# A change to a kernel

A Trainium2 kernel in raw Bass. Each change is traced through the code before it is run; then its result is given, and at the end why.

## The inputs

From the reference program:

~~~python
D_MODEL = 1024
BATCH = 1
SEQ = 128
DEPTH = 1
DEC_BATCH = 1
DEC_SEQ = 256
PAST_LEN = 128
GRID_W = 64
POOL_WIDTH = 512
POOL_GROUPS = 4
POOL_GROUP_DIM = POOL_WIDTH // POOL_GROUPS
POOL_WINDOWS = (2, 4, 8, 16)
MLSTM_HEADS = 4
MLSTM_HEAD_DIM = 128
MLSTM_WIDTH = MLSTM_HEADS * MLSTM_HEAD_DIM
MIX_WIDTH = POOL_WIDTH + MLSTM_WIDTH
N_DIR = 2
GATE_COLS = N_DIR * 2 * MLSTM_HEADS
IN_COLS = POOL_WIDTH + 4 * MLSTM_WIDTH + GATE_COLS
CHUNK = 64
N_EXPERTS = 64
TOP_K = 6
N_EXPERT_GROUPS = 8
TOPK_GROUPS = 4
EXPERT_DIM = 256
SHARED_DIM = 256
ROUTED_SCALE = 2.5
N_MOD = 6
EPS = 1e-6
kernel_name = "hybrid_pool_mlstm_moe_flow_step"
_drawn_inputs = setup_inputs
def setup_inputs(seed: int = 0) -> dict:
    key = jax.random.key(seed)
    ks = jax.random.split(key, 26)
    D = D_MODEL
    H, Dh = MLSTM_HEADS, MLSTM_HEAD_DIM
    def nrm(k, shape, s):
        return jax.random.normal(k, shape, jnp.float32) * s
    def gain(k):
        return 1.0 + nrm(k, (DEPTH, D), 0.05)
    b_i = nrm(ks[0], (DEPTH, N_DIR, 1, H), 0.1)
    b_f = 3.0 + 3.0 * jax.random.uniform(ks[1], (DEPTH, N_DIR, 1, H), jnp.float32)
    return {
        "x_prompt": nrm(ks[2], (BATCH, SEQ, D), 1.0),
        "x_sample": nrm(ks[3], (DEC_BATCH, DEC_SEQ, D), 1.0),
        "state_C": nrm(ks[4], (DEC_BATCH, DEPTH, N_DIR, H, Dh, Dh), 0.3),
        "state_n": nrm(ks[5], (DEC_BATCH, DEPTH, N_DIR, H, Dh), 0.3),
        "state_m": nrm(ks[6], (DEC_BATCH, DEPTH, N_DIR, H), 1.0),
        "c": nrm(ks[7], (DEC_BATCH, D), 1.0),
        "c_ctx": nrm(ks[8], (D,), 1.0),
        "w_ada": nrm(ks[9], (DEPTH, D, N_MOD * D), 0.5 * D ** -0.5),
        "b_ada": nrm(ks[10], (DEPTH, N_MOD * D), 0.1),
        "g_pre_mix": gain(ks[11]),
        "w_in": nrm(ks[12], (DEPTH, D, IN_COLS), D ** -0.5),
        "b_gate": jnp.concatenate([b_i, b_f], axis=2),
        "w_pool": nrm(ks[13], (DEPTH, POOL_GROUPS, POOL_GROUP_DIM, POOL_GROUP_DIM), POOL_GROUP_DIM ** -0.5),
        "pool_scale": 1.0 + nrm(ks[14], (DEPTH, POOL_WIDTH), 0.1),
        "w_out": nrm(ks[15], (DEPTH, MIX_WIDTH, D), MIX_WIDTH ** -0.5),
        "g_post_mix": gain(ks[16]),
        "g_pre_ffn": gain(ks[17]),
        "w_router": nrm(ks[18], (DEPTH, D, N_EXPERTS), D ** -0.5),
        "b_router": nrm(ks[19], (DEPTH, N_EXPERTS), 0.01),
        "w_expert_gu": nrm(ks[20], (DEPTH, N_EXPERTS, D, 2 * EXPERT_DIM), D ** -0.5),
        "w_expert_down": nrm(ks[21], (DEPTH, N_EXPERTS, EXPERT_DIM, D), EXPERT_DIM ** -0.5),
        "w_shared_gu": nrm(ks[22], (DEPTH, D, 2 * SHARED_DIM), D ** -0.5),
        "w_shared_down": nrm(ks[23], (DEPTH, SHARED_DIM, D), SHARED_DIM ** -0.5),
        "g_post_ffn": gain(ks[24]),
    }
def setup_inputs(seed=0):
    import zlib
    import numpy as np
    out = dict(_drawn_inputs(seed))
    spreads = {}
    factors = {'g_post_ffn': 4.048}
    for name, (base, spread) in spreads.items():
        noise = np.random.default_rng([zlib.crc32(name.encode()), seed]).standard_normal(out[name].shape)
        drawn = base * np.exp(spread * noise) if base else spread * noise
        out[name] = __import__('jax').numpy.asarray(drawn.astype(out[name].dtype))
    for name, factor in factors.items():
        out[name] = (out[name] * factor).astype(out[name].dtype)
    return out
~~~

## The kernel

This version passes the check below. Parts that the changes do not touch are left out, as marked.

~~~python
from contextlib import ExitStack
import numpy as np
import concourse.bass as bass
from concourse import mybir
P = 128
D = 1024
NC = D // P
T_CTX, T_LAT = 128, 256
T = T_CTX + T_LAT
NT = T // P
GRID_W = 64
WINDOWS = (2, 4, 8, 16)
H = 4
DH = 128
DV = DH + 1
MW = H * DH
# ... lines 17 to 36 left out
ROUNDS = -(-(T - BLOCK) // CAP)
# ... lines 38 to 95 left out
    slot, use, counts, refill, nxt = list(range(SLOTS)), [0] * SLOTS, [1] * SLOTS, [], SLOTS
# ... lines 97 to 120 left out
C_IDENT = 0
# ... lines 122 to 150 left out
def pool_constants():
    c = np.zeros((P, len(WINDOWS), T_CTX + 2 * T_LAT), np.float32)
    for g, w in enumerate(WINDOWS):
        c[:, g, 0:T_CTX] = (box(T_CTX, w) - np.eye(T_CTX)).T
        lat = (np.kron(box(T_LAT // GRID_W, w), box(GRID_W, w)) - np.eye(T_LAT)).T
        c[:, g, T_CTX:] = lat.reshape(2, P, T_LAT).transpose(1, 0, 2).reshape(P, 2 * T_LAT)
    return c.reshape(P, -1)
class Chain:
    def __init__(self, engine, semaphore, count=0):
        self.engine, self.semaphore, self.count = engine, semaphore, count
    def add(self, instruction):
        instruction.then_inc(self.semaphore, 1)
        self.count = self.count + 1
    def wait(self):
        self.engine.wait_ge(self.semaphore, self.count)
# ... lines 166 to 168 left out
def build_layer(nc, t_in, t_out):
    with ExitStack() as ctx:
        cursor = [(nc.sbuf_base + 31) // 32 * 32]
        def at(name, shape, offset, dt=F32):
            return nc.alloc_sbuf_tensor_at(name, shape, dt, offset=offset)
# ... lines 174 to 185 left out
        w_gu, w_dn, w_lo, tail = [], [], [], []
        for s in range(PSLOTS):
            w_lo.append(at(f"w_lo{s}", [P, NC, 2 * F], cursor[0], F32R))
            w_gu.append(place(f"w_gu{s}", [P, NC, 2 * F]))
# ... lines 190 to 196 left out
        index = at("index", [P, ROUNDS, NE], cursor[0] + 7680)
# ... lines 198 to 205 left out
        w_hi = [at(f"w_hi{k}", [P, NC // 2, MW], tail[k], F32R) for k in range(2)]
# ... lines 207 to 231 left out
        BC = region(24576)
        Z = region(49152)
        w_gu.append(at("w_gu4", [P, NC, 2 * F], Z + 24576))
        w_dn.append(at("w_dn4", [P, 2, D], Z + 40960))
        assert cursor[0] <= nc.sbuf_usable_end, (cursor[0], nc.sbuf_usable_end)
        ident = const[:, C_IDENT:C_IDENT + P]
# ... lines 238 to 246 left out
        g_t = at("g_t", [36, T], BC + 3072)
        g_b = at("g_b", [36, T], BC + 4608)
        g_u = at("g_u", [36, T], BC + 6144)
# ... lines 250 to 259 left out
        wgs = at("wgs", [P, NC, 32], BC + 16384)
        e_t = [at("e0", [P, 4, P], BC + 15104), at("e1", [P, 4, P], BC + 17152)]
# ... lines 262 to 268 stand in the diff
        act_s = at("act_s", [P, 2, P], BC + 16384)
        actT_s = at("actT_s", [P, 2, P], BC + 17408)
# ... lines 271 to 283 left out
        poolm = at("poolm", [P, len(WINDOWS), T_CTX + 2 * T_LAT], Z + 32832)
        c0n = at("c0n", [P, 2 * H, DV], Z + 43072)
        gT = at("gT", [P, 3, NT, 2 * H], Z + 47200)
# ... lines 287 to 294 stand in the diff
        ada_acc = {5: at("ada_acc5", [P, 2, 512], Z + 4096),
                   6: at("ada_acc6", [P, 2, 512], BC + 10240), 7: at("ada_acc7", [P, 2, 512], Z),
# ... lines 297 to 333 left out
        psum = ctx.enter_context(nc.psum_tensor("psum", [P, 8 * 512], F32))
        def bank(b, a=0, z=512):
            return psum[:, 512 * b + a:512 * b + z]
# ... lines 337 to 349 left out
        mod_ready, modT_done, modT_ready = sem("mod_ready"), sem("modT_done"), sem("modT_ready")
        mod_a_ready, h1_act, h1_dve = sem("mod_a_ready"), sem("h1_act"), sem("h1_dve")
        gates_done, z_done, z_act = sem("gates_done"), sem("z_done"), sem("z_act")
        gate_part_ready = sem("gate_part_ready")
        abs_ready, soft_ready, scans_ready, w_ready, nat_ready = (
            sem("abs_ready"), sem("soft_ready"), sem("scans_ready"), sem("w_ready"), sem("nat_ready"))
        gT_done, gT_ready, em_ready, ktok_done, ktok_ready = (
            sem("gT_done"), sem("gT_ready"), sem("em_ready"), sem("ktok_done"), sem("ktok_ready"))
        w_lo_last = sem("w_lo_last")
        w_hi_ready, w_lo_ready, half_used = sem("w_hi_ready"), sem("w_lo_ready"), sem("half_used")
        th_ready, tl_ready, mhi_ready = sem("th_ready"), sem("tl_ready"), sem("mhi_ready")
# ... lines 361 to 397 left out
        def rows_to_dram(engine, m, first, end, semaphore):
            engine.dma_start(mod_dram[m, first:end, :].rearrange("i (j x) -> j i x", j=4), modrow[m:m + 97:32, first:end, :])\
                .then_inc(semaphore, 16)
        def row_from_dram(engine, dst, m, first, semaphore):
            engine.dma_start(dst, mod_dram[m:m + 1, first:first + 2, :].rearrange("m i x -> m (i x)").broadcast_to([P, D]))\
# ... lines 403 to 411 left out
        order = ["a0", "a2", "q", "a1", "a3", "a4", "a5", "k", "v", "a6", "a7", "o", "u", "a8", "a9",
                 "w0", "w1", "a10", "a11", "s"]
        chunk = {name: i for i, name in enumerate(order)}
# ... lines 415 to 435 left out
        by_act = [n for n, (w, _) in enumerate(z_units) if w in "qkvou"]
        ends = {n: w for n, (w, _) in enumerate(z_units) if n + 1 == len(z_units) or z_units[n + 1][0] != w}
        def wait_chunk(engine, name):
            engine.wait_ge(gu_used[chunk[name] % PSLOTS], chunk[name] // PSLOTS + 1)
        def wait_unit(engine, n):
            if n in ends:
                wait_chunk(engine, ends[n])
            else:
# ... lines 444 to 450 stand in the diff
        SPLIT = [(w, half) for w in ("q", "k", "v", "o", "u", "w0", "w1") for half in range(2)]
        PARTS = ((0, 2), (2, 4), (4, 6), (6, 8))
        ON_ACT = (3, 7)
        def half_free(engine, k):
            if k >= 2:
                w, half = SPLIT[k - 2]
                if half == 0:
# ... lines 458 to 470 stand in the diff
            s = chunk["w1"] % PSLOTS
            engine.wait_ge(w_hi_ready, LAST_HALF + 1)
            engine.tensor_tensor(w_lo[s][:, first:end, :], w_gu[s][:, first:end, :],
                                 w_hi[1][:, first - 4:end - 4, :].bitcast(F32), ALU.subtract).then_inc(semaphore, 1)
# ... lines 475 to 480 left out
        MAXIMA = ((slice(0, 32), slice(0, T), slice(0, T)),
                  (slice(32, 36), slice(0, T_CTX), slice(T_CTX - 1, None, -1)),
                  (slice(32, 36), slice(T_CTX, T), slice(T - 1, T_CTX - 1, -1)))
        def natural(d, tile):
            if d == 0:
                return slice(P * tile, P * tile + P)
            first = T_CTX - 1 if tile == 0 else T - 1 - P * (tile - 1)
            last = first - P
            return slice(first, last if last >= 0 else None, -1)
# ... lines 490 to 514 left out
        HALF = (slice(0, NC // 2), slice(NC // 2, NC))
# ... lines 516 to 540 left out
        def columns_of(b, c):
            first = unit[b][c, 0]
            steps = [unit[b][c, g] - first for g in (1, 2)]
            assert all(unit[b][c, g] == first + sum(d for n, d in enumerate(steps) if g >> n & 1)
# ... lines 545 to 547 left out
            at_bit = [slice(None) if 1 << (4 - n) in steps else first >> (4 - n) & 1 for n in range(5)]
# ... lines 549 to 554 left out
        def _(sp):
# ... lines 556 to 569 left out
            for turn, name in enumerate(issued):
# ... lines 571 to 574 left out
                if name == "q" and "q" in issued[turn + 1:]:
                    sp.dma_start(w_gu[s][:, 0:NC // 2, :], chunk_source(name)[:, 0:NC // 2, :]).then_inc(q_in, 16)
                    continue
                if name == "q":
                    sp.dma_start(w_gu[s][:, NC // 2:NC, :], chunk_source(name)[:, NC // 2:NC, :]).then_inc(gu_in[s], 16)
                    continue
                sp.dma_start(w_gu[s][:, :, :], chunk_source(name)).then_inc(gu_in[s], 16)
                if name == "a6":
                    constants_of_mixer()
                if name == "s":
                    wait_chunk(sp, "w1")
                    sp.dma_start(w_dn[s][:, :, :], w_sdn).then_inc(dn_in[s], 16)
            for e in (0, 1, 2, 4, 3):
# ... lines 588 to 595 left out
                for h in HALF:
                    sp.dma_start(w_gu[e][:, h, :], w_egu[e, :, h, :]).then_inc(gu_half(e, h), 16)
# ... lines 598 to 600 left out
            for k in range(GROUPS):
# ... lines 602 to 606 left out
                for half, h in enumerate(HALF):
                    for n, e in chosen_e.items():
# ... lines 609 to 615 left out
                        if not halved(n):
                            if half == 0:
                                sp.wait_ge(gu_used[s], pre(s) + 2 * (USE_OF[n]))
                                sp.dma_start(w_gu[s][:, :, :], w_egu[bass.ds(e, 1)].rearrange("e p c n -> p (e c) n"))\
# ... lines 620 to 623 left out
                        sp.dma_start(w_gu[s][:, h, :], src.rearrange("e p c n -> p (e c) n"))\
# ... lines 625 to 629 left out
                if ending:
                    for n, e in chosen_e.items():
                        s = SLOT_OF[n]
                        fourth = w_egu[bass.ds(e, 1), :, 3 * NC // 4:NC, :]
                        sp.dma_start(w_gu[s][:, 3 * NC // 4:NC, :], fourth.rearrange("e p c n -> p (e c) n"))\
# ... lines 635 to 658 left out
            def over_pair(jj, q):
                for half in range(2):
# ... lines 661 to 663 left out
                    sp.dma_start(w_gu[s][:, :, :], w_egu[bass.ds(e, 1)].rearrange("e p c n -> p (e c) n"))\
# ... lines 665 to 686 left out
            for n in range(2):
                cols = slice(512 * n, 512 * (n + 1))
# ... lines 689 to 693 left out
        def _(a):
            own = Chain(a, act_own)
            a.wait_ge(zeroed, 1)
            for m, name in enumerate(("c_ctx", "c")):
# ... lines 698 to 708 left out
            def high(k):
                w, half = SPLIT[k]
# ... lines 711 to 716 left out
                a.activation(w_hi[half][:, :, :], w_gu[i % PSLOTS][:, 4 * half:4 * half + 4, :], ACT.Copy)\
                    .then_inc(w_hi_ready, 1)
            high(0)
            def shifted(c):
                for m, (lo, hi) in enumerate(((0, T_CTX), (T_CTX, T))):
                    a.activation(hT[:, c, lo:hi], psum[:, T * c + lo:T * c + hi], ACT.Identity,
                                 bias=modT[:, 0, c, m:m + 1], scale=modT[:, 1, c, m:m + 1]).then_inc(h1_act, 1)
            def high_tokens(first, end):
                here = [c for c in range(end) if c in ON_ACT]
                a.wait_ge(h1_dve, 2 * (end - len(here)))
                if here:
                    a.wait_ge(h1_act, 2 * len(here))
                a.activation(tT_hi[first // 4][:, first % 4:end - 4 * (first // 4), :], hT[:, first:end, :], ACT.Copy)\
                    .then_inc(th_ready, 1)
# ... lines 731 to 741 left out
            def z_evac(n):
                w, i = z_units[n]
                wait_unit(a, n)
                if w == "q":
                    a.activation(qT[:, i, :], bank(z_bank(n), 0, T), ACT.Copy).then_inc(z_act, 1)
                elif w == "k":
                    a.activation(kT[:, i, :], bank(z_bank(n), 0, T), ACT.Copy, scale=DH ** -0.5).then_inc(z_act, 1)
                elif w == "u":
                    a.activation(u_tok[:, i, :], bank(z_bank(n)), ACT.Copy).then_inc(z_act, 1)
                elif w == "v":
                    a.activation(v1[:, i, :, 0:DH], bank(z_bank(n)).rearrange("p (h e) -> p h e", h=H), ACT.Copy).then_inc(z_act, 1)
                else:
                    a.activation(o_tok[:, i, :], bank(z_bank(n)), ACT.Sigmoid).then_inc(z_act, 1)
            high(2)
            own.link(a.activation(sum_sq2[:, 0:1], eps, ACT.Exp))
# ... lines 757 to 768 stand in the diff
            a.wait_ge(mod_a_ready, 2)
            for m in range(2):
# ... lines 771 to 773 left out
            for n in range(4, 8):
                z_evac(n)
            high(5)
            high(6)
# ... lines 778 to 784 stand in the diff
            high(8)
            for n in range(11, 14):
                z_evac(n)
# ... lines 788 to 793 left out
            for n in range(14, 17):
                z_evac(n)
            high(11)
            def high_pool():
                a.wait_ge(yp_ready, 3)
                a.activation(tT_hi[0][:, :, :], hT[:, 0:4, :], ACT.Copy).then_inc(th_ready, 1)
            def numerators(n):
# ... lines 801 to 805 left out
                for i in range(1, NT):
                    a.activation(nd[n % 2][:, i, :], bank(7, DV * (i - 1), DV * i), ACT.Copy,
                                 scale=gT[:, 2, i, row:row + 1]).then_inc(nd_ready, 1)
                a.activation(c0n[:, row, :], bank(7, 2 * DV, 3 * DV), ACT.Copy).then_inc(c_ready, 1)
            def exponentials(n):
# ... lines 811 to 814 left out
                a.activation(kw[n % 2][:, :], k_tok[:, DH * h:DH * (h + 1)], ACT.Copy,
                             scale=gT[:, 2, 0, row:row + 1]).then_inc(kw_ready, 1)
# ... lines 817 to 819 left out
                for b, (ks, qs) in enumerate(blocks(d)):
                    src = em[d][:, qs, :] if ks == qs else bank(4 + d, P * qs, P * qs + P)
                    ins = a.activation(e_t[n % 2][:, b, :], src, ACT.Exp, bias=gT[:, 0, ks, row:row + 1])
# ... lines 823 to 839 left out
            def norm_mix(i):
                if i < NT - 1:
                    a.wait_ge(wo_done, i + 1)
                else:
                    wait_chunk(a, "w1")
# ... lines 845 to 1010 left out
        def _(v):
# ... lines 1012 to 1018 left out
            own.link(v.memset(sel[:, :, :], 0.0))
            for m in range(2):
# ... lines 1021 to 1026 stand in the diff
            own.link(v.reciprocal(rstd, sum_sq))
            for i in range(NT):
                v.tensor_scalar(xn[:, i, :], x[:, i, :], rstd[:, i:i + 1], None, ALU.mult).then_inc(xn_ready, 1)
            v.wait_ge(const_in, 16)
            v.tensor_copy(ident_r[:, :], const[0:36, C_IDENT:C_IDENT + 36]).then_inc(mx_ready, 1)
            own.link(v.tensor_reduce(gate_row[:, :], ident.rearrange("p (j r) -> p r j", j=4), AX.X, ALU.add))
# ... lines 1033 to 1035 left out
            def ada_evac(i):
                if i == 0:
                    v.wait_ge(rows_in, 16 * 8)
                if i in ada_acc:
                    v.wait_ge(ada_summed, i - 4)
                    v.tensor_tensor(modrow[:, i, :], ada_out(i), modrow[:, i, :], ALU.add)                        .then_inc(mod_ready, 1)
                    return
                wait_chunk(v, f"a{max(i, 2 + i % 2)}")
                v.tensor_tensor(modrow[:, i, :], ada_direct(i), modrow[:, i, :], ALU.add)\
                    .then_inc(mod_ready, 1)
# ... lines 1046 to 1048 left out
            def modulation(half):
                ada_evac(half)
                ada_evac(2 + half)
                v.wait_ge(mod_ready, 2 * half + 2)
# ... lines 1053 to 1059 left out
            def shifted(c):
                if c + 1 in ON_ACT:
                    v.wait_ge(h1_act, 2 * ON_ACT.index(c + 1) + 2)
                for m, (lo, hi) in enumerate(((0, T_CTX), (T_CTX, T))):
                    v.tensor_scalar(hT[:, c, lo:hi], psum[:, T * c + lo:T * c + hi], modT[:, 1, c, m:m + 1],
                                    modT[:, 0, c, m:m + 1], ALU.mult, ALU.add).then_inc(h1_dve, 1)
            def low_tokens(n):
                first, end = PARTS[n]
                v.wait_ge(th_ready, n + 1)
                if first >= 4:
                    v.wait_ge(gates_done, 1)
                v.tensor_tensor(tT_lo[:, first:end, :], hT[:, first:end, :],
                                tT_hi[first // 4][:, first % 4:end - 4 * (first // 4), :].bitcast(F32), ALU.subtract)\
# ... lines 1073 to 1079 left out
            def ada_sums(i, c_first=0, c_end=NC):
                n = chunk[f"a{i}"]
                s = n % PSLOTS
                done = 15 * sorted(ada_acc).index(i)
                if c_first == 0:
                    v.wait_ge(gu_in[s], 16 * (n // PSLOTS + 1))
                    if i >= 6:
# ... lines 1087 to 1093 stand in the diff
                    for m in range(2):
                        part = bank(6 + m)
                        out, w, k = part if c < NC - 1 else ada_acc[i][:, m, :], w_gu[s][:, c, :], scT[:, c, m:m + 1]
                        if c == 0:
                            v.tensor_scalar(out, w, k, None, ALU.mult).then_inc(ada_part, 1)
                            continue
                        v.wait_ge(ada_part, done + 2 * (c - 1) + m + 1)
                        if (c, m) == (NC - 1, 1):
                            v.wait_ge(ada_part, done + 15)
                        ins = v.scalar_tensor_tensor(out, w, k, part, ALU.mult, ALU.add)
                        ins.then_inc(*((gu_used[s], 1) if (c, m) == (NC - 1, 1) else (ada_part, 1)))
            v.wait_ge(gate_in, 16 * 5)
            v.wait_ge(gates_done, 3)
            for b, dst in enumerate((g_in, g_lf)):
                own.add(v.tensor_scalar(dst[0:32, :], bank(6, 0, T)[64 * b:64 * b + 32, :], b_gate[0:32, b:b + 1], None, ALU.add))
                for tile in range(NT):
                    ins = v.tensor_scalar(dst[32:36, P * tile:P * tile + P],
                                          bank(6, 0, T)[64 * b + 32:64 * b + 36, natural(1, tile)],
# ... lines 1112 to 1114 left out
            v.scalar_tensor_tensor(g_t[:, :], g_lf[:, :], -1.0, g_lf[:, :], ALU.mult, ALU.max).then_inc(abs_ready, 1)
            own.link(v.tensor_scalar(g_lf[:, :], g_lf[:, :], 0.0, None, ALU.min))
            v.wait_ge(soft_ready, 1)
            own.link(v.tensor_tensor(g_lf[:, :], g_lf[:, :], g_t[:, :], ALU.subtract))
            SEG = ((0, T_CTX), (T_CTX, T))
            for lo, hi in SEG:
                own.add(v.tensor_tensor_scan(g_b[:, lo:hi], g_lf[:, lo:hi], g_lf[:, lo:hi], 0.0, ALU.add, ALU.bypass))
            own.wait()
            own.link(v.tensor_tensor(g_u[:, :], g_in[:, :], g_b[:, :], ALU.subtract))
            for (lo, hi), init in zip(SEG, (0.0, m0)):
                own.add(v.tensor_tensor_scan(g_mx[:, lo:hi], g_u[:, lo:hi], g_u[:, lo:hi], init, ALU.max, ALU.max))
            own.wait()
# ... lines 1127 to 1144 stand in the diff
            ada_evac(6)
            ada_evac(7)
            ada_sums(8, 6)
            ada_sums(9)
# ... lines 1149 to 1158 left out
            def modulations():
                v.wait_ge(mod_ready, 10)
# ... lines 1161 to 1231 left out
            for i in range(NT):
                v.wait_ge(mhi_ready, i + 1)
                v.tensor_tensor(tT_lo[:, 4:8, P * i:P * i + P], bank(6 + i % 2).rearrange("p (h t) -> p h t", h=H),
                                tT_hi[1][:, :, P * i:P * i + P].bitcast(F32), ALU.subtract).then_inc(mT_ready, 1)
# ... lines 1236 to 1257 left out
            def low_part(i):
                v.wait_ge(hi_ready, i + 1)
                v.tensor_tensor(h_lo[:, i, :, :], hp[:, :].rearrange("p (q c) -> p c q", c=NC),
                                h_hi[:, i, :, :].bitcast(F32), ALU.subtract)\
# ... lines 1262 to 1285 left out
            v.wait_ge(mod_ready, 12)
# ... lines 1287 to 1431 left out
            v.tensor_scalar(diag_s[:, :], ident[0:NE, 0:NE], items[0:NE, 1:2], None, ALU.mult).then_inc(order_item_ready, 1)
# ... lines 1433 to 1456 left out
            def over_items():
# ... lines 1458 to 1474 left out
                v.tensor_scalar(diag_r[:, :], ident[:, 0:N_OVER + 2], items[:, 1:2], None, ALU.mult).then_inc(item_ready, 1)
# ... lines 1476 to 1482 left out
            def low_y(p, source=Y):
                v.wait_ge(yhi_ready, p + 1)
                v.tensor_tensor(y_lo[:, :], bank(source, 0, 1024), y_hi[:, :].bitcast(F32), ALU.subtract).then_inc(y_ready, 1)
            def low_y_halves(source):
                for n in range(2):
                    cols = slice(512 * n, 512 * (n + 1))
                    v.wait_ge(yhi_ready, GROUPS + n)
                    v.tensor_tensor(y_lo[:, cols], bank(source + n), y_hi[:, cols].bitcast(F32), ALU.subtract).then_inc(y_ready, 1)
# ... lines 1491 to 1512 left out
            def group(k):
                b, j = BATCH_OF[k]
                nxt = found_after(k - 1) if k else None
                if nxt is not None:
                    for m, g in enumerate(BATCHES[nxt]):
# ... lines 1518 to 1540 left out
            def f_add_closing(p):
                if p in ADDED:
                    n = ADDED.index(p)
# ... lines 1544 to 1568 left out
            def gated_half(i, n):
                v.wait_ge(total_done, NT * n + i + 1)
                cols = slice(512 * n, 512 * (n + 1))
                v.tensor_tensor(last_t[i][:, cols], bank(TOTAL_BANK[2 * i + n]), gate_rows[min(i, 1)][:, cols], ALU.mult)\
                    .then_inc(gated_ready, 1)
            def result(i, made):
# ... lines 1575 to 1577 left out
                for cols in [slice(0, D)] if i < NT - 1 else [slice(0, 512), slice(512, D)]:
# ... lines 1579 to 1597 left out
            with v.If(n_pairs < 1):
                own.link(v.tensor_copy(ident_f[:, :], ident))
                for c in range(5):
                    cols = slice(512 * (c % 2), 512 * (c % 2 + 1))
                    v.wait_ge(fhi_ready, c + 1)
                    v.tensor_tensor(f_lo[:, c // 2, cols], f_acc[:, c // 2, cols], f_hi[:, c, :].bitcast(F32), ALU.subtract)\
# ... lines 1604 to 1628 left out
        def _(g):
            g.wait_ge(zeroed, 2)
            ada_rows = t_in["b_ada"][0].rearrange("(i j x) -> j i x", i=12, j=4)
            for m in range(2):
                g.dma_start(modrow[m:m + 97:32, :, :], ada_rows).then_inc(rows_in, 16)
                for n, name in enumerate(("g_pre_mix", "g_post_mix", "g_pre_ffn")):
# ... lines 1635 to 1645 left out
                        .then_inc(gate_in, 16)
            for k in range(1, 8):
# ... lines 1648 to 1654 stand in the diff
                g.wait_ge(mxlo_ready, n + 1)
            for k in range(8, 12):
                low(g, k)
            g.wait_ge(th_ready, len(PARTS) + 1)
            g.tensor_tensor(tT_lo[:, 0:4, :], hT[:, 0:4, :], tT_hi[0][:, :, :].bitcast(F32), ALU.subtract).then_inc(tl_ready, 1)
# ... lines 1660 to 1664 left out
            for m in range(2):
                for k, first in enumerate((4, 8, 6)):
                    row_from_dram(g, bc[:, 3 * m + k, :], m, first, bc_in[m])
            low(g, 12)
            last_low(g, 4, LAST_CUT, w_lo_ready)
# ... lines 1670 to 1684 left out
        def _(t):
            def ada(i):
                n = chunk[f"a{i}"]
                s = n % PSLOTS
                if i == 0:
                    t.wait_ge(sc_ready, 1)
# ... lines 1691 to 1700 stand in the diff
                                       scT[:, c, :], w_gu[s][:, c, P * j:P * j + P],
                                       start=(c == 0), stop=(c == NC - 1), tile_position=(0, 32 * j))
                ins.then_inc(gu_used[s], 1)
            def ada_total(i):
                wait_chunk(t, f"a{i}")
                t.wait_ge(sel_ready, 2)
# ... lines 1707 to 1713 stand in the diff
                                       sel[:, m, :], ada_acc[i][:, m, P * j:P * j + P],
                                       start=(m == 0), stop=(m == 1), tile_position=(0, 32 * j))
                ins.then_inc(ada_summed, 1)
            t.wait_ge(const_in, 16)
            for i in range(NT):
                t.wait_ge(xn_ready, i + 1)
                for c in range(NC):
                    ins = t.transpose(psum[:, T * c + P * i:T * c + P * i + P], xn[:, i, P * c:P * c + P], ident)
            ada(0)
            ada(2)
# ... lines 1724 to 1727 left out
            def modulation_T(half):
# ... lines 1729 to 1731 left out
                for i in (half, 2 + half):
                    ins = t.matmul(bank(6, P + 8 * i, P + 8 * i + 8), modrow[:, i, :],
                                   ident.rearrange("p (j r) -> p j r", j=4)[:, :, 0:2], start=True, stop=True)
# ... lines 1735 to 1738 left out
            def q_part(h, half, product, js):
                s = chunk["q"] % PSLOTS
                cols = slice(DH * h, DH * (h + 1))
                for j in js:
                    c = 4 * half + j
                    w = w_lo[s][:, c, cols] if product == WL_TI else w_hi[half][:, j, cols]
                    x_part = tT_lo[:, c, :] if product == WI_TL else tT_hi[half][:, j, :]
                    ins = t.matmul(bank(z_bank(h), 0, T), w, x_part, start=(c == 0 and product == WI_TI),
                                   stop=(c == NC - 1 and product == WL_TI))
                return ins
# ... lines 1749 to 1755 stand in the diff
                for n, js in enumerate(((0, 1), (2, 3))):
                    t.wait_ge(tl_ready, 2 * half + n + 1)
# ... lines 1758 to 1764 stand in the diff
                        ins.then_inc(gu_used[chunk["q"] % PSLOTS] if h == H - 1 else z_done, 1)
                return ins
# ... lines 1767 to 1785 left out
            def q_chunk():
                q_high((0, 1, 2), 0)
                ada(1)
                q_high_low((0, 1, 2), 0)
                ada(3)
# ... lines 1791 to 1793 left out
                t.wait_ge(mod_ready, 4)
# ... lines 1795 to 1802 left out
                q_low(range(H), 1)
            def z_chunk(w):
# ... lines 1805 to 1811 stand in the diff
                        if half == 0 and prior is not None:
                            t.wait_ge(z_act, by_act.index(prior) + 1)
                        for j in range(4):
                            c = 4 * half + j
                            if w == "k":
                                cols = slice(DH * i, DH * (i + 1))
                                ins = three(t, bank(z_bank(n), 0, T), (w_hi[half][:, j, cols], w_lo[s][:, c, cols]),
                                            (tT_hi[half][:, j, :], tT_lo[:, c, :]), c == 0, c == NC - 1)
                            else:
                                cols = slice(P * i, P * (i + 1))
                                ins = three(t, bank(z_bank(n)), (tT_hi[half][:, j, cols], tT_lo[:, c, cols]),
                                            (w_hi[half][:, j, :], w_lo[s][:, c, :]), c == 0, c == NC - 1)
                        if half:
                            ins.then_inc(gu_used[s] if n in ends else z_done, 1)
                            if w == "v":
# ... lines 1827 to 1840 stand in the diff
                for h in range(H):
                    ins = t.transpose(bank(0, DH * h, DH * (h + 1)), kT[:, h, 0:P], ident)
                ins.then_inc(ktok_done, 1)
            for w in "qkvou":
                if w == "q":
# ... lines 1846 to 1853 stand in the diff
                    keys_T()
                if w == "u":
# ... lines 1856 to 1859 left out
            t.wait_ge(z_act, 17)
            t.wait_ge(mod_ready, 8)
            def differences(g):
                if g >= 2:
                    t.wait_ge(dT_ready, g - 1)
                cols = slice(P * g, P * g + P)
                b = bank(2 + g % 2, 0, T)
                t.matmul(b[:, 0:T_CTX], u_tok[:, 0, cols], poolm[:, g, 0:T_CTX], start=True, stop=True)
                for k in range(2):
                    ins = t.matmul(b[:, T_CTX:T], u_tok[:, 1 + k, cols],
                                   poolm[:, g, T_CTX + T_LAT * k:T_CTX + T_LAT * (k + 1)], start=(k == 0), stop=(k == 1))
                ins.then_inc(dT_done, 1)
            def pooled(g):
                t.wait_ge(dT_ready, g + 1)
                if g == 0:
                    t.wait_ge(mod_ready, 10)
# ... lines 1876 to 1888 left out
            def minus_maxima(n):
# ... lines 1890 to 1892 left out
                q = slice(32 * d, 32 * d + H)
# ... lines 1894 to 1921 left out
            def wo_step(n, half, i):
                s = chunk[f"w{n}"] % PSLOTS
                for j in range(4):
                    c = 4 * half + j
                    cols = slice(P * i, P * (i + 1))
                    ins = three(t, bank(2 * i + n), (tT_hi[half][:, j, cols], tT_lo[:, c, cols]),
                                (w_hi[half][:, j, :], w_lo[s][:, c, :]), c == 0, c == NC - 1)
                if half == 0 and i == NT - 1:
                    ins.then_inc(half_used, 1)
                elif half == 1 and i == NT - 1:
# ... lines 1932 to 1938 stand in the diff
                t.wait_ge(yml_ready, i + 1)
                if i == 0:
# ... lines 1941 to 1944 left out
                for h in range(H):
                    ins = t.transpose(bank(6 + i % 2, P * h, P * h + P), hsum[:, i, DH * h:DH * (h + 1)], ident)
                ins.then_inc(mT_done, 1)
            wo_step(0, 0, 0)
            wo_step(0, 0, 1)
            mixed_T(0)
# ... lines 1951 to 1964 stand in the diff
            wo_step(1, 1, 1)
            wo_step(1, 1, 2)
            s_sh = PSLOTS - 1
            def tokens_T(i):
                t.wait_ge(hp_ready, i + 1)
                for c in range(NC):
                    ins = t.transpose(bank(2 * i, P * c, P * c + P), hp[:, c::NC], ident)
                    if c % 4 == 3:
                        ins.then_inc(h2T_done, 1)
            def sh_gu(i, first, end):
                t.wait_ge(gu_in[s_sh], 16 * PRE)
                for c in range(first, end):
                    if c % 4 == 0:
                        t.wait_ge(h2T_ready, 2 * i + c // 4 + 1)
                    ins = t.matmul(bank(SH_BANK[i]), hT[:, c, P * i:P * i + P], w_gu[s_sh][:, c, :],
# ... lines 1980 to 1991 left out
            def logits(i):
                t.wait_ge(routed_ready, 1 if i < NT - 1 else 2)
                for q in range(2):
                    ins = t.matmul(bank(6, NE * i, NE * (i + 1)), routed_T[:, i, :], ident[:, NE * q:NE * q + NE],
                                   start=(q == 0), stop=(q == 1))
                return ins
            def transposes(count, src, target=7):
                t.wait_ge(a_ready, count)
                for j in range(2):
                    ins = t.transpose(bank(target, P * j, P * j + P), src[:, j, :], ident)
# ... lines 2002 to 2024 left out
            ada(10)
            tokens_T(0)
            ada(11)
# ... lines 2028 to 2037 left out
            t.wait_ge(mod_ready, 12)
# ... lines 2039 to 2071 left out
            def slots(rows, weights, j, owners):
                end = 2 + 2 * owners
                for i in range(NT):
                    ins = t.matmul(bank(7, 16 * j, 16 * j + end), rows[:, i, :], weights[:, i, 0:end],
                                   start=(i == 0), stop=(i == NT - 1))
                ins.then_inc(slots_done, 1)
            def batch_slots(b):
                for j, k in enumerate(BATCHES[b]):
# ... lines 2080 to 2087 left out
            def tiles_of(group_slots, width):
                made = []
                for s, first, end in group_slots:
                    for col in range(first, end, width):
                        made.append((s, slice(col, col + width), col + width == end))
# ... lines 2093 to 2097 left out
            def gate_up(tiles, column, uses, in_halves, cs=range(NC), target=GATE):
                for c in cs:
# ... lines 2100 to 2353 left out
~~~

## The check

Each version is built for the chip and then run in the instruction-level simulator with its race detector on. The run must end, and the outputs must be finite and agree with the reference within bounds. A version can fail by a data race, a semaphore race, a deadlock, NaN or inf, wrong values, a read of memory that it has not written, or a refusal by the build. The simulator fills memory that was never written with NaN and refuses most reads of bytes that still belong to an earlier tile.

## Change 1, to the kernel above

~~~diff
--- before.py
+++ after.py
@@ -262,7 +262,7 @@
         p_t = [at("p0", [P, 4, P], BC + 19200), at("p1", [P, 4, P], BC + 21248)]
         dT = [at("dT0", [P, T], BC + 6144), at("dT1", [P, T], BC + 7712)]
         w_pool = at("w_pool", [P, len(WINDOWS), P], BC + 21248)
-        g_nat = at("g_nat", [36, 3, T], BC + 15104)
+        g_nat = at("g_nat", [72, T], BC + 17408)
         bc = at("bc", [P, 6, D], BC)
         hgT = at("hgT", [P, NC * BATCH, P], BC)
         hgT_over = at("hgT_over", [P, NC, P], BC)
@@ -287,8 +287,9 @@
         emT = at("emT", [P, NT, 2 * H], Z + 47488)
         modT = at("modT", [P, 2, NC, 2], Z + 47584)
         def ada_direct(i):
-            j = 3 if i == 4 else i % 4
-            return bank(6 + i % 2, P * j, P * j + P)
+            if i == 4:
+                return bank(1, 0, P)
+            return bank(6 + i % 2, P * (i % 4), P * (i % 4) + P)
         def ada_out(i):
             return bank(5 if i in (5, 7) else 6 if i == 9 else 1, 0, P)
         sel = at("sel", [P, 2, 32], BC + 23296)
@@ -444,7 +445,7 @@
                 engine.wait_ge(z_done, n + 1 - sum(m < n for m in ends))
         def z_bank(n):
             w, i = z_units[n]
-            return (1, 2, 0, 7)[i] if w == "q" else 2 + i
+            return {"q": (1, 2, 0, 7), "k": (4, 3, 2, 5)}.get(w, (4, 3, 2))[i]
         def before(n):
             same = [m for m in range(n) if z_bank(m) == z_bank(n)]
             return same[-1] if same else None
@@ -458,13 +459,15 @@
                     engine.wait_ge(half_used, k // 2)
                 else:
                     wait_chunk(engine, w)
+        PIECES = 4
         def low(engine, k):
             w, half = SPLIT[k]
             s = chunk[w] % PSLOTS
-            cs = slice(4 * half, 4 * half + 4)
             engine.wait_ge(w_hi_ready, k + 1)
-            engine.tensor_tensor(w_lo[s][:, cs, :], w_gu[s][:, cs, :], w_hi[half][:, :, :].bitcast(F32), ALU.subtract)\
-                .then_inc(w_lo_ready, 1)
+            for j in range(PIECES):
+                c = 4 * half + j
+                engine.tensor_tensor(w_lo[s][:, c, :], w_gu[s][:, c, :], w_hi[half][:, j, :].bitcast(F32), ALU.subtract)\
+                    .then_inc(w_lo_ready, 1)
         LAST_HALF = SPLIT.index(("w1", 1))
         LAST_CUT = 6
         def last_low(engine, first, end, semaphore):
@@ -757,12 +760,17 @@
             a.wait_ge(abs_ready, 1)
             own.link(a.activation(g_t[:, :], g_t[:, :], ACT.Exp, scale=-1.0))
             a.activation(g_t[:, :], g_t[:, :], ACT.Ln, bias=1.0).then_inc(soft_ready, 1)
-            for n in range(4):
-                z_evac(n)
+            z_evac(0)
+            z_evac(1)
             high(3)
+            z_evac(2)
+            z_evac(3)
             a.wait_ge(scans_ready, 1)
             a.activation(g_t[:, 0:T_CTX], g_u[:, 0:T_CTX], ACT.Exp, bias=g_lf[:, T_CTX - 1:T_CTX]).then_inc(w_ready, 1)
             a.activation(g_t[:, T_CTX:T], g_lf[:, T_CTX:T], ACT.Exp, bias=m0).then_inc(w_ready, 1)
+            a.wait_ge(w_ready, 2)
+            for n, rows in enumerate((g_u, g_b, g_t)):
+                a.dma_start(g_nat[32 * n + H:32 * n + 2 * H, :], rows[0:H, :]).then_inc(nat_ready, 16)
             for d in range(2):
                 a.dma_start(t_out[4][0, 0, d].rearrange("(h o) -> h o", o=1),
                             g_b[32 * d:32 * d + H, T_CTX - 1:T_CTX]).then_inc(m_out, 16)
@@ -778,7 +786,7 @@
             for n in range(8, 11):
                 z_evac(n)
             high(7)
-            a.wait_ge(gT_ready, 1)
+            a.wait_ge(gT_ready, 2)
             a.activation(emT[:, :, :], gT[:, 1, :, :], ACT.Exp, scale=-1.0).then_inc(em_ready, 1)
             for rows, dst, src in MAXIMA:
                 a.activation(mx_hi[rows, dst], g_lf[rows, src], ACT.Copy).then_inc(mxhi_ready, 1)
@@ -1021,6 +1029,7 @@
                 v.memset(sel[:, m, m:m + 1], 1.0).then_inc(sel_ready, 1)
             v.memset(wgs[:, :, :], 0.0).then_inc(zeroed, 1)
             own.add(v.memset(gate_sum[:, :], 0.0))
+            own.add(v.memset(g_nat[:, :], 0.0))
             own.add(v.memset(v1[:, :, :, DH:DV], 1.0))
             own.wait()
             v.wait_ge(sq_ready, 1)
@@ -1087,7 +1096,7 @@
                         wait_chunk(v, f"a{i - 1}")
                     if i == 5:
                         v.wait_ge(z_act, 4)
-                        v.wait_ge(mod_ready, 5)
+                        v.wait_ge(abs_ready, 1)
                     elif i == 9:
                         v.wait_ge(ada_summed, 2)
                 for c in range(c_first, c_end):
@@ -1127,18 +1136,20 @@
             own.add(v.tensor_scalar(g_lf[:, :], g_mx[:, :], -1.0, None, ALU.mult))
             own.wait()
             v.tensor_tensor(g_b[:, :], g_b[:, :], g_mx[:, :], ALU.add).then_inc(scans_ready, 1)
+            ada_sums(5)
             ada_evac(4)
-            ada_sums(5)
             v.wait_ge(scans_ready, 1)
             v.wait_ge(w_ready, 2)
             for n, rows in enumerate((g_u, g_b, g_t)):
-                v.tensor_copy(g_nat[0:32, n, :], rows[0:32, :]).then_inc(nat_ready, 1)
-                v.tensor_copy(g_nat[32:36, n, 0:T_CTX], rows[32:36, natural(1, 0)]).then_inc(nat_ready, 1)
-                v.tensor_copy(g_nat[32:36, n, T_CTX:T], rows[32:36, T - 1:T_CTX - 1:-1]).then_inc(nat_ready, 1)
+                here = slice(32 * n, 32 * n + H)
+                v.tensor_copy(g_nat[here, 0:T_CTX], rows[32:36, natural(1, 0)]).then_inc(nat_ready, 1)
+                v.tensor_copy(g_nat[here, T_CTX:T], rows[32:36, T - 1:T_CTX - 1:-1]).then_inc(nat_ready, 1)
             ada_sums(6)
             ada_sums(7, 0, 4)
             v.wait_ge(gT_done, NT)
-            v.tensor_copy(gT[:, :, :, :].rearrange("p a i r -> p (a i r)"), bank(1, T, T + 72)).then_inc(gT_ready, 1)
+            rows_T = bank(1, T, T + 72).rearrange("p (i a r) -> p a i r", i=NT, a=3)
+            for d in range(2):
+                v.tensor_copy(gT[:, :, :, H * d:H * d + H], rows_T[:, :, :, H * (1 - d):H * (1 - d) + H]).then_inc(gT_ready, 1)
             ada_evac(5)
             ada_sums(7, 4)
             ada_sums(8, 0, 6)
@@ -1648,7 +1659,7 @@
                 low(g, k)
             g.wait_ge(m_out, 32)
             g.wait_ge(mxhi_ready, 3)
-            g.wait_ge(w_lo_ready, 8)
+            g.wait_ge(w_lo_ready, PIECES * 8)
             for n, (rows, dst, src) in enumerate(MAXIMA):
                 g.tensor_tensor(mx_lo[rows, dst], g_lf[rows, src], mx_hi[rows, dst].bitcast(F32), ALU.subtract)\
                     .then_inc(mxlo_ready, 1)
@@ -1691,10 +1702,8 @@
                 t.wait_ge(gu_in[s], 16 * (n // PSLOTS + 1))
                 if i >= 4:
                     t.wait_ge(mod_ready, max(i - 1, 4))
-                if i == 4:
-                    t.wait_ge(abs_ready, 1)
-                if i > 4:
-                    t.wait_ge(z_act, 4)
+                if i >= 4:
+                    t.wait_ge(z_act, 1 if i == 4 else 4)
                 for c in range(NC):
                     for j in range(4):
                         ins = t.matmul(ada_direct(i)[32 * j:32 * j + 32, :],
@@ -1707,7 +1716,7 @@
                 t.wait_ge(mod_ready, min(i - 1, 7))
                 t.wait_ge(z_act, 8)
                 if i >= 6:
-                    t.wait_ge(gT_ready, 1)
+                    t.wait_ge(gT_ready, 2)
                 for m in range(2):
                     for j in range(4):
                         ins = t.matmul(ada_out(i)[32 * j:32 * j + 32, :],
@@ -1749,7 +1758,7 @@
             def q_high(heads, half):
                 t.wait_ge(w_hi_ready, half + 1)
                 for n, js in enumerate(((0, 1), (2, 3))):
-                    t.wait_ge(th_ready, 2 * half + 2 if half == 0 else 2 * half + n + 1)
+                    t.wait_ge(th_ready, 2 * half + n + 1)
                     for h in heads:
                         q_part(h, half, WI_TI, js)
             def q_high_low(heads, half):
@@ -1758,7 +1767,7 @@
                     for h in heads:
                         q_part(h, half, WI_TL, js)
             def q_low(heads, half):
-                t.wait_ge(w_lo_ready, half + 1)
+                t.wait_ge(w_lo_ready, PIECES * (half + 1))
                 for h in heads:
                     ins = q_part(h, half, WL_TI, range(4))
                     if half:
@@ -1805,7 +1814,7 @@
                 units = [n for n, (name, _) in enumerate(z_units) if name == w]
                 s = chunk[w] % PSLOTS
                 for half in range(2):
-                    t.wait_ge(w_lo_ready, SPLIT.index((w, half)) + 1)
+                    t.wait_ge(w_lo_ready, PIECES * (SPLIT.index((w, half)) + 1))
                     for n in units:
                         i = z_units[n][1]
                         prior = before(n)
@@ -1827,14 +1836,14 @@
                                 gates_T(i)
                     if half == 0:
                         ins.then_inc(half_used, 1)
+                        if w == "k":
+                            ada(4)
             def gates_T(tile):
-                t.wait_ge(nat_ready, 9)
-                for a_ in range(3):
-                    col = T + 24 * a_ + 8 * tile
-                    ins = t.matmul(bank(1, col, col + 2 * H), g_nat[:, a_, P * tile:P * tile + P],
-                                   ident[0:36, 0:64].rearrange("p (d r) -> p d r", d=2)[:, :, 0:H],
-                                   start=True, stop=True)
-                ins.then_inc(gT_done, 1)
+                t.wait_ge(nat_ready, 6 + 16 * 3)
+                col = T + 24 * tile
+                t.matmul(bank(1, col, col + 24), g_nat[:, P * tile:P * tile + P],
+                         ident[0:72, 0:96].rearrange("p (a r) -> p a r", a=3)[:, :, 0:2 * H],
+                         start=True, stop=True).then_inc(gT_done, 1)
             def keys_T():
                 t.wait_ge(z_act, 8)
                 t.wait_ge(abs_ready, 1)
@@ -1846,8 +1855,6 @@
                     q_chunk()
                 else:
                     z_chunk(w)
-                if w == "q":
-                    ada(4)
                 if w == "o":
                     ada_total(6)
                     ada_total(7)
@@ -1932,7 +1939,7 @@
                     ins.then_inc(gu_used[s], 1)
                 elif half == 1 and n == 1:
                     ins.then_inc(wo_done, 1)
-            t.wait_ge(w_lo_ready, SPLIT.index(("w0", 0)) + 1)
+            t.wait_ge(w_lo_ready, PIECES * (SPLIT.index(("w0", 0)) + 1))
             t.wait_ge(tl_ready, len(PARTS) + 1)
             t.wait_ge(p_ready, 2 * H)
             def mixed_T(i):
@@ -1951,14 +1958,14 @@
             mixed_T(1)
             wo_step(0, 0, 2)
             mixed_T(2)
-            t.wait_ge(w_lo_ready, SPLIT.index(("w0", 1)) + 1)
+            t.wait_ge(w_lo_ready, PIECES * (SPLIT.index(("w0", 1)) + 1))
             for i in range(NT):
                 t.wait_ge(mT_ready, i + 1)
                 wo_step(0, 1, i)
-            t.wait_ge(w_lo_ready, SPLIT.index(("w1", 0)) + 1)
+            t.wait_ge(w_lo_ready, PIECES * (SPLIT.index(("w1", 0)) + 1))
             wo_step(1, 0, 0)
             wo_step(1, 0, 1)
-            t.wait_ge(w_lo_ready, LAST_HALF + 1)
+            t.wait_ge(w_lo_ready, PIECES * LAST_HALF + 1)
             t.wait_ge(w_lo_last, 1)
             wo_step(1, 1, 0)
             wo_step(1, 0, 2)
~~~

### Trace

1. The hunks, in order.
 - `g_nat`: [36,3,T] at BC+15104 becomes [72,T] at BC+17408.
 - `ada_direct(4)`: bank 6 or 7 becomes bank 1, columns 0:128.
 - `z_bank`: k becomes 4,3,2,5, and v/o/u become 4,3,2.
 - `low`: four subtractions per half, so `w_lo_ready` counts by 4.
 - ScalarE: `high(3)` moves between `z_evac(1)` and `z_evac(2)`; three DMAs into `g_nat` on `nat_ready`; `gT_ready` wait 2.
 - VectorE: memset of `g_nat`; `ada_sums(5)` waits on `abs_ready` instead of `mod_ready` 5 and goes before `ada_evac(4)`; six copies into `g_nat`; two copies into `gT`.
 - GpSimd: wait `PIECES * 8`.
 - TensorE: `ada(4)` waits on `z_act` 1 and moves into the k chunk; `ada_total` waits on `gT_ready` 2; `q_high` waits on `th_ready` `2 * half + n + 1`; the `w_lo_ready` thresholds are scaled; `gates_T` becomes one matmul per tile.

2. `g_nat` placement. `wgs` takes 8*32*4 = 1024 bytes, BC+16384 to BC+17408. `g_nat` takes 1536 bytes, up to BC+18944, so the two touch without overlap. `e1` (BC+17152 to BC+19200) overlaps it, but the exponentials need `gT` as bias, which comes after the `g_nat` matmuls. Any tenants before the memset would be in lines left out.

3. `g_nat` contents. Do rows and columns agree? VectorE writes partitions 32n to 32n+3 from rows 32:36 (backward), and the DMA writes 32n+4 to 32n+7 from rows 0:4 (forward). The memset fills the rest, so K=72 reads no unwritten byte. The moving operand is `ident[0:72, 0:96]` seen as 3 by 32, cut to 8: 24 columns. Tile 0 lands at 384:408 and tile 2 at 432:456, inside bank 1. In the copy, d=0 takes source columns 4:8 (forward) and d=1 takes 0:4 (backward). They agree. The starting partitions 0, 32 and 64 are ordinary for VectorE.

4. `nat_ready`. Six VectorE increments and three DMAs of 16 give 54, and `6 + 16 * 3` is 54. The wait equals the whole sum, so no subset meets it. The Trainium skill's DMA page advises a dedicated semaphore for a DMA; the full total is still unambiguous here. The DMAs follow `scans_ready` and `w_ready` 2, so `g_u`, `g_b` and `g_t` are written, and the memset precedes through `own.wait()` on VectorE.

5. `w_lo_ready`. k=0 gives 4. `low(g, 7)` brings it to 32, which is `PIECES * 8`. k=12 brings it to 52, and `last_low` adds one: 53 = 4*13+1. For k half 1 the threshold is 4*(3+1)=16. Each piece reads `w_hi[half][:, j, :]` against c = 4*half+j, the same elements as before. Who runs `low` for k=0 is in lines left out.

6. `z_bank`. k0 in bank 4, k1 in bank 3 and k3 in bank 5 have no prior unit; k2 in bank 2 follows q1, so `z_act` 2. v0, v1 and v2 follow k0, k1 and k2, so `z_act` 5, 6 and 7. The old transposes in banks 3 to 5 are consumed before q's second half gets its tokens. No conflict.

7. `ada(4)` in bank 1. q head 0 held bank 1 and `z_act` 1 covers its read. VectorE reads it in `ada_evac(4)`, ahead of its six copies; `gates_T` writes bank 1 only after `nat_ready` 54. `ada_total(6)` comes after `gT_ready` 2. `ada_sums(5)` in banks 6 and 7 no longer meets `ada_direct(4)`: bank 7 is freed by `z_act` 4, and bank 6's gates were read by VectorE itself. Closed.

8. Can the new order deadlock? `high(3)` needs k loaded into slot 3 (freed by a1) and chunk q used. `q_chunk` ends without needing `z_evac(2)` in any printed line. `ada(4)` needs a4 in slot 1 (freed by a2) and `z_act` 1, which comes before `high(3)`. `ada_sums(5)` needs a5 in slot 2, after q. No cycle appears.

9. `q_high`, half 0. The old wait was `th_ready` 2 for both n; now n=0 waits on 1. The operands: js (0,1) read `tT_hi[0][:, 0:2]`, which `PARTS[0]` = (0,2) writes, so `th_ready` 1 suffices for reading. What about the output banks? Heads 0, 1 and 2 write `bank(z_bank(h), 0, T)`, banks 1, 2 and 0: psum columns 512:896, 1024:1408 and 0:384.

10. The same columns hold the transposes of xn at `T * c`: c=0 at 0:384, c=1 at 384:768, c=2 at 768:1152, c=3 at 1152:1536. They are read by `shifted(c)`, on VectorE for c=0,1,2 and ScalarE for c=3. Head 0's write to 512:896 covers c=2's 768:896, and head 1's write to 1024:1408 covers more of c=2 and c=3.

11. What does `th_ready` 1 prove? `high_tokens(0, 2)` waits on `h1_dve` 2*(2-0) = 4: the two segments each of c=0 and c=1. c=2's are increments 5 and 6, and are not implied. Under the old wait, `high_tokens(2, 4)` needed `h1_dve` 2*(4-1) = 6 and `h1_act` 2, so all of banks 0 to 2 had been read. The removed strength was also the bank guard.

12. Does another line restore it? `w_hi_ready` 1 comes from `high(0)`, issued before any shift. `q_part` has no wait. `q_chunk` starts with `q_high((0, 1, 2), 0)`; the waits on `tl_ready` and `mod_ready` 4 come later. In the printed lines nothing on TensorE orders the first matmul against VectorE's `shifted(2)`. `shifted(2)` even waits for ScalarE's `shifted(3)`, which delays it. Later c=2 data could be overwritten, and even on disjoint columns the PSUM page of the Trainium skill forbids a TensorE write and a VectorE read in one bank and quadrant at once.

13. Weighing. The counts, the layout of `g_nat`, the new banks and the slot order close. The q matmul with `start=True` into bank 1 has no printed ordering with VectorE's read of chunk 2 in that bank. Timing may often let the read go first, so a hang or wrong numbers are less direct; a race detector looks at ordering. The forecast is a data race in PSUM banks 1 and 2, with the reservation that an omitted TensorE line before `q_chunk` might wait for the shifts.

Verdict before the run: it fails with a data race (chance of passing: 14 in 100).

### Result

The version failed with a data race.

~~~text
PsumBankConflict: PSUM bank conflict (core 0): PE WRITE(psum) and the earlier DVE READ(psum) both use PSUM bank 1, partitions 0-31, and nothing orders them: the earlier instruction is DVE instruction #30 and engine PE is only synchronized with DVE instructions through #28.
Prior Instruction I-2724 : DVE TensorScalarPtr out=[dt.float32@hT_73_set+896:[[3072, 128], [1, 256]]] in=[dt.float32@psum_set+896:[[4096, 128], [1, 256]], dt.float32@modT_157_set+21:[[32, 128], [1, 1]], dt.float32@modT_157_set+5:[[32, 128], [1, 1]]] op0=AluOpType.mult reverse0=False op1=AluOpType.add reverse1=False apply_transpose=False is_tensor_scalar_addr=False is_scalar_tensor_tensor=False is_tensor_tensor_scan=False negate_second_output=False  update:S[h1_dve]++1
Current Instruction I-7222 :  PE Matmult wait:S[th_ready]>=1 out=[dt.float32@psum_set+512:[[4096, 128], [1, 384]]] in=[dt.float32r@tT_hi0_76_set:[[1536, 128], [1, 384]], dt.float32r@w_hi0_74_set:[[2048, 128], [1, 128]]] start_tensor_calc=True stop_tensor_calc=False tile_size=(128, 128) tile_position=(0, 0) 
~~~

## Trying a fix

Steps 9 to 12 found this. The DVE read at `psum` 896 is `shifted(2)`'s second segment, #30; the PE write at 512 is head 0 under `th_ready` 1, synchronized only through #28. The repair must cover all c=2 and c=3 reads; `th_ready` 2 does.

~~~diff
--- before.py
+++ after.py
@@ -1759,5 +1759,5 @@
                 t.wait_ge(w_hi_ready, half + 1)
                 for n, js in enumerate(((0, 1), (2, 3))):
-                    t.wait_ge(th_ready, 2 * half + n + 1)
+                    t.wait_ge(th_ready, 2 * half + 2 if half == 0 else 2 * half + n + 1)
                     for h in heads:
                         q_part(h, half, WI_TI, js)
~~~

`th_ready` 2 follows `h1_dve` 6 and `h1_act` 2, so every read of banks 0 to 2 precedes the first q matmul, as before the change. No count, tile or semaphore is added, and no cycle forms. The remaining risk is a fault hidden behind this first one: a left-out earlier tenant under the `g_nat` memset, a left-out reader of the moved banks, or a `w_lo_ready` increment mixed from two engines. Those make failure possible, though a pass is more likely. Chance of passing: 77 in 100.

The patched version passed the check.

The run confirms that `th_ready` 2 for half 0 ends the conflict and that no second fault stops this check; the patched version was not run on a chip. The patch cures the fault with slightly more order than needed: the lowered `th_ready` counts together with a wait for `h1_dve` 6 before the first q matmul would do, since `shifted(2)` itself waits on `h1_act` 2; that form was not run. It gives up the start of n=0 before ScalarE's copy of chunks 2 and 3. The forecast's doubts about left-out lines were guesses.

## Why change 1 failed

The deciding rule comes from the message and from the PSUM page of the Trainium skill: two engines must not use one bank and quadrant with nothing ordering them, even on disjoint columns. Before the change the larger `th_ready` count protected these banks, although it was written as a wait on input tokens. By that page a run on a chip could end with `PSUM_COLLISION` or wrong data where the accesses overlap in time.

The trace in hindsight. The forecast was right, and by the real cause. Steps 9 to 12 decided it and hold.

Step 1 is loose in one place: the old `ada_direct(4)` was bank 6, columns 384:512, and never bank 7. The result settles the doubt in step 13 about an omitted TensorE line: none ordered the read. The calls of `high_tokens` and the value of `PSLOTS` used in step 8 stand in left-out lines. The patched version keeps the changes that steps 2 to 8 closed, and together they pass this check; none was run alone.

To carry over. When a wait on an input is lowered to the pieces an instruction reads, check what the old count also proved about the PSUM banks it writes: here, that every transpose still held in them had been read.
